# Transformer layer: gated differential and dilated attention, then a 32-expert mixture

A Trainium2 kernel in Tile, and a series of changes to it. Each change is traced through the code, then its result is given.

The kernel projects 256 tokens through weight chunks split into a high and a low part, runs differential and dilated attention from hooks placed between the projection steps, and normalises the result into x1. It then walks 32 experts in the order of SCHED: prepare gathers token rows by one-hot matmuls, way_in and way_out run the expert's two products, and add_to_y accumulates gate-weighted rows into the PSUM tiles y. Expert weights stream through ten ring slots; done frees the next load when a chunk has been consumed in the order of SEQUENCE. Work handed to later(delay, f) is emitted after that many calls of step. A tile's slot passes to the next tile of its tag once all readers of the old tile have finished; the tag "oh" of wk0, a pool made in lines left out, has one slot. A loop at the end serves experts whose tokens exceed their planned blocks.

## The kernel

This version passes the check below. Parts that the changes do not touch are left out, as marked.

~~~python
from contextlib import ExitStack
import concourse.bass as bass
import concourse.tile as tile
from concourse import mybir
from concourse._compat import with_exitstack
F32 = mybir.dt.float32
F32R = mybir.dt.float32r
BF = mybir.dt.bfloat16
I32 = mybir.dt.int32
U32 = mybir.dt.uint32
AF = mybir.ActivationFunctionType
OP = mybir.AluOpType
AX = mybir.AxisListType
PSUM = bass.MemoryType.PSUM
T = 256
D = 1024
NE = 32
ALPHA = 2.0 ** 0.25
EPS = 1e-5
LAMBDA_INIT = 0.2
NEG = -1e30
BLOCKS = {2: (64, 64), 3: (64, 64)}
BLOCKS.update({_r: (64,) for _r in (0, 1, *range(4, 18))})
BLOCKS.update({_r: (32,) for _r in range(18, NE)})
_by = {"d": [2, 3], "l": list(range(4, 18)), "s": list(range(18, NE))}
SCHED = [(r, BLOCKS[r]) for r in [0, 1] + [_by[x].pop(0) for x in "ssdssdllsllsllsllsllsllsllssss"]]
NST = 2
SEQUENCE = [(j, c) for j in (0, 1) for c in (0, 1)] + [(0, 4), (0, 5), (1, 2), (1, 3), (1, 4), (1, 5)]
SEQUENCE[2:2] = [(0, 2), (0, 3)]
for _j in range(2, NE):
    _out = [(_j - 1, 4), (_j - 1, 5)] if _j > 2 else []
    _end = [(_j, 2), (_j, 3)]
    SEQUENCE += [(_j, 0), (_j, 1)] + (_out + _end if _j < NE - 1 else _end + _out)
SEQUENCE += [(NE - 1, 4), (NE - 1, 5)]
RESIDUAL = (10, 12)
SLOT = 4112
AHEAD, PITCH = 3, 12
PARTS = (3, 6, 7, 8, 10, 12)
FILLS = [(5, 6, 1), (11, 7, 1), (12, 3, 1), (13, 2, 1), (17, 6, 1), (18, 1, 1), (18, 6, 1)]
DIL = """77 s00; 79 n00 s01; 81 n01; 82 s10; 83 t0; 84 n10 s11; 85 u0; 86 n11 s20; 88 t1 n20 s21; 89 u1; 90 n21;
    91 s30; 92 n30; 93 s31; 95 n31; 98 o0; 99 t2; 100 u2 o1; 101 t3; 102 u3 o2; 103 o3"""
VCS = (("a", 0), ("a", 2), ("a", 4), ("a", 6)), (("a", 0), ("a", 0), ("v", 0), ("v", 0))
POOLS = (82, 85, 88, 91, 94, 95, 97, 99)
C_ID, C_IO = 0, 128
C_KEY, C_POS, C_CAP, C_IOE, C_FOLD = 256, 288, 320, 352, 384
C_KEYC, C_ECOL, C_NH = 416, 417, 418
C_IO32, C_SUM = 419, 547
NCONST = 611
C_TRI, C_CC, C_SS = 0, 128, 160
NFIRST = 192
@with_exitstack
def layer(ctx: ExitStack, tc: tile.TileContext, x_tok, x_t, wmix, b_gate, lam, subln, ln, lnc, w_r, b_r, *rest):
    nc = tc.nc
    EW = rest[0:4] + rest[8:10]
    more, mask0, w_mixed, (b_down, consts, first, masks, out) = rest[4], rest[5], rest[6:8] + rest[10:12], rest[12:]
    def bcast(ap):
        return bass.AP(tensor=ap.tensor, offset=ap.offset, ap=[[0, 128]] + [list(a) for a in ap.ap])
    cp = ctx.enter_context(tc.tile_pool(name="cp", bufs=1, side="left"))
    ringa = ctx.enter_context(tc.tile_pool(name="ringa", bufs=3, side="left"))
    xp = ctx.enter_context(tc.tile_pool(name="xp", bufs=1, side="right"))
    gp = ctx.enter_context(tc.tile_pool(name="gp", bufs=1, side="right"))
    xw = [ringa.tile([128, 4, 768], F32, tag="slot", name="xw") for _ in range(2)]
    for k0, k1 in ((0, 1), (1, 2), (2, 3), (3, 4), (4, 6), (6, 8)):
        nc.sync.dma_start(xw[k0 // 4][:, k0 % 4:k0 % 4 + k1 - k0], x_t[:, k0:k1])
    x1 = xp.tile([128, 2, D], F32)
    def wchunk(i):
        w = ringa.tile([128, SLOT], F32, tag="slot", name="w")
        nc.sync.dma_start(w[:, 0:4096], wmix[i - 1] if i < 16 else w_mixed[i - 16])
        return w
    wch = {1: wchunk(1)}
    cst = cp.tile([128, NCONST], F32)
# ... lines 72 to 75 left out
    lrow = cp.tile([32, 128], F32)
    nc.sync.dma_start(lrow, ln)
    tri = cp.tile([128, 128], BF)
    ones = cp.tile([128, 128], BF)
# ... lines 80 to 83 left out
    mp = mix.enter_context(tc.tile_pool(name="mp", bufs=1, side="right"))
    ws = mix.enter_context(tc.tile_pool(name="ws", bufs=4, side="right"))
    att2 = ExitStack()
    early = ctx.enter_context(tc.tile_pool(name="ringe", bufs=1, side="left"))
    ytile = gp.tile([128, SLOT], F32R, tag="g0", name="ytile")
    g4 = gp.tile([128, SLOT], F32, tag="g1", name="vgates")[:, 0:4096].rearrange("p (i f) -> p i f", i=2)
    ap = att.enter_context(tc.tile_pool(name="ap", bufs=1, side="left"))
    sc = att2.enter_context(tc.tile_pool(name="sc", bufs=2, side="right"))
    ps1s = ExitStack()
    ps1 = ps1s.enter_context(tc.tile_pool(name="ps1", bufs=1, space=PSUM))
    cs1 = ap.tile([128, NFIRST], F32)
    nc.sync.dma_start(cs1, first)
    msk = ap.tile([128, 896], F32)
    nc.sync.dma_start(msk[:, 0:256], mask0)
    nc.sync.dma_start(msk[:, 256:], masks)
    lamt = ap.tile([128, 4, 64], F32, name="lamt")
    slg = ap.tile([128, 128], F32, name="slg")
    nc.sync.dma_start(lamt.rearrange("p a d -> p (a d)"), bcast(lam))
    nc.sync.dma_start(slg, bcast(subln))
    def small(shape, name):
        return ws.tile(shape, F32, name=name, bufs=1)
# ... lines 105 to 111 left out
    bc = mp.tile([128, D], F32, tag="bc", name="bgate")
    def slots8(names, n):
        return [mp.tile([128, 2064], F32R, tag=f"a{i}", name=x)[:, 0:2048].rearrange("p (k t) -> p k t", k=n)
                for i, x in enumerate(names)]
    xh, xl = slots8(("xh", "xl"), 8)
    def split(h, l, src, engine=nc.vector):
        nc.scalar.copy(h, src)
        engine.tensor_tensor(l, src, h.bitcast(F32), op=OP.subtract)
    warm = ps1.tile([128, 128], F32, tag="s", name="warm", bufs=2)
    for i in range(31):
        nc.tensor.matmul(warm, ones, ones, start=i == 0, stop=i == 30)
    lsum = cp.tile([128, 4], F32)
    waiting = []
    def step(f):
        f()
        for d in waiting:
            d[0] -= 1
        due = [d for d in waiting if d[0] <= 0]
        waiting[:] = [d for d in waiting if d[0] > 0]
        for d in due:
            d[1]()
    def later(delay, f):
        waiting.append([delay, f])
    def drain():
        while waiting:
            waiting.pop(0)[1]()
    CH = [0, 1, 2, 3, 4, 6, 7, 9, 10, 5, 8, 11, 12, 16, 13, 14, 15, 17, 18, 19]
    SEQ = []
    for i in CH:
        SEQ += [(i, k, 0) for k in range(8)] if i < 16 else [(i, k, c) for c in range(2) for k in range(4)]
    parts, made = {}, [0]
    def fresh():
        h = ws.tile([128, 512], F32R, tag="wh", name="wh")
        l = ws.tile([128, 512], F32R, tag="wl", name="wl")
        return h, l
    def ahead(n):
        while made[0] < min(n, len(SEQ)):
# ... lines 149 to 152 left out
            if (i, c) == (19, 0):
                if k == 0:
                    w3.append(gp.tile([128, SLOT], F32R, tag="g1", name="w3"))
                hl = [w3[0][:, (2 * k + u) * 512:(2 * k + u) * 512 + 512] for u in range(2)]
            else:
                hl = fresh()
            if i == 0:
                src = xw[k // 4][:, k % 4, T:]
            elif i < 16:
                src = wch[i][:, k * 512:k * 512 + 512]
            else:
                src = wch[i][:, c * 2048 + k * 512:c * 2048 + k * 512 + 512]
            split(*hl, src, nc.gpsimd if made[0] - 1 in POOLS else nc.vector)
            parts[i, k, c] = hl
    w3 = []
    def tile_of(x, t):
        return x[..., t * 128:t * 128 + 128]
    def turn_of(x, t):
        return x[:, t:T:2]
    def classes(x):
        return x.rearrange("p (t c i) -> p c i t", t=2, c=4)
    def three(o, ah, al, hl, k, t, first, last, of=tile_of):
        h, l = of(ah[:, k], t), of(al[:, k], t)
        n = 0
        for o in o if isinstance(o, tuple) else (o,):
            cs = slice(n, n + o.shape[1])
            n = cs.stop
            nc.tensor.matmul(o, h, hl[0][:, cs], start=first, stop=False)
            nc.tensor.matmul(o, h, hl[1][:, cs], start=False, stop=False)
            nc.tensor.matmul(o, l, hl[0][:, cs], start=False, stop=last)
    def run(i, k, c, acc, ah, al, ka, first, last, of=tile_of):
        p = CH.index(i)
        s_ = SEQ.index((i, k, c)) % 8
        if s_ == (1 if p else 5) and p + 2 < len(CH):
            wch[CH[p + 2]] = wchunk(CH[p + 2])
        ahead(8 * p + s_ + 1 + AHEAD)
        def f():
            for t in range(2):
                three(acc[t], ah, al, parts[i, k, c], ka, t, first, last, of)
        step(f)
        for hook in hooks.get((p, s_), ()):
            hook()
    hooks = {}
    def at(p, s_, f):
        hooks.setdefault((p, s_), []).append(f)
    def proj(i, of=turn_of):
        acc = [ps1.tile([128, 512], F32, tag="acc", name="acc", bufs=4) for _ in range(2)]
        for k in range(8):
            run(i, k, 0, acc, xh, xl, k, k == 0, k == 7, of)
        return acc
    def proj_qk(i):
# ... lines 204 to 206 left out
        for t in range(2):
            nc.scalar.copy(q[:, t], acc[t])
        qv = q.rearrange("p t (h e) -> p t h e", e=64)
        qT = ap.tile([128, 4, T], F32, tag="qkT", name="qT", bufs=6)
        def flip(t):
            p = ps1.tile([128, 4, 128], F32, tag="tp", name="tp", bufs=2)
            for c in range(4):
                nc.tensor.transpose(p[:, c], q[:, t, c * 128:c * 128 + 128], ident)
            nc.vector.tensor_copy(qT[:, :, t * 128:t * 128 + 128], p)
        for t in range(2):
            ra = ap.tile([128, 8, 16], F32, tag="ra", name="ra", bufs=2)
            rb = ap.tile([128, 8, 16], F32, tag="rb", name="rb", bufs=2)
# ... lines 219 to 227 left out
    def proj_v(i):
        acc = proj(i)
        v = vs[:, i > 2]
        for t in range(2):
            nc.scalar.copy(v[:, t], acc[t])
        return v
# ... lines 234 to 238 left out
                def out(t=t, u=u):
                    copy = nc.vector.tensor_copy if eng == "v" else nc.scalar.copy
                    copy(vc[g * 64:g * 64 + 64, 2 * t + u], acc[t][u * 64:u * 64 + 64])
# ... lines 242 to 245 left out
    def y_tile(i):
        return ytile[:, i * 2048:i * 2048 + 2048].rearrange("p (u k t) -> p u k t", u=2, k=4)
# ... lines 248 to 253 left out
    def lambdas():
        scr = ap.tile([128, 64], F32, tag="ya", name="scr", bufs=2)
        for j in range(2):
            nc.vector.tensor_tensor_reduce(scr, lamt[:, 2 * j], lamt[:, 2 * j + 1], scale=1.0, scalar=0.0,
                                           op0=OP.mult, op1=OP.add, accum_out=lsum[:, j:j + 1])
        nc.scalar.activation(lsum[:, 0:2], lsum[:, 0:2], AF.Exp)
        nc.vector.tensor_scalar(lsum[:, 2:3], lsum[:, 0:1], lsum[:, 1:2], LAMBDA_INIT, op0=OP.subtract, op1=OP.add)
        nc.vector.tensor_scalar(neglam, lsum[:, 2:3], -1.0, None, op0=OP.mult)
        nc.vector.tensor_scalar(slg, slg, 1.0 - LAMBDA_INIT, None, op0=OP.mult)
        nc.vector.tensor_copy(tri, cs1[:, C_TRI:C_TRI + 128])
    def head(h):
        e = sc.tile([128, 2, 384], F32, tag="e", name="e", bufs=2)
        st = sc.tile([128, 16], F32, tag="st", name="st")
        of, MASK = (slice(0, 128), slice(128, 384)), (msk[:, 256:384], msk[:, 0:256])
        def scores():
            s = [ps1.tile([128, 384], F32, tag="s", name="s", bufs=2) for _ in range(2)]
# ... lines 270 to 283 left out
        def difference():
            nc.vector.reciprocal(st[:, 12:16], st[:, 8:12])
            nc.vector.tensor_scalar(st[:, 14:16], st[:, 14:16], neglam, None, op0=OP.mult)
            for t in range(2):
                nc.vector.tensor_scalar(e[:, 1, of[t]], e[:, 1, of[t]], st[:, 14 + t:15 + t], None, op0=OP.mult)
                nc.vector.scalar_tensor_tensor(e[:, 0, of[t]], e[:, 0, of[t]], st[:, 12 + t:13 + t], e[:, 1, of[t]],
                                               op0=OP.mult, op1=OP.add)
        aT = sc.tile([128, 3, 128], F32, tag="pT", name="aT", bufs=2)
        yn = ap.tile([128, 2, 128], F32, tag="ya", name="yn", bufs=2)
        sq = sc.tile([128, 8], F32, tag="sq", name="sq")
        o = []
        def flip():
            p = ps1.tile([128, 3, 128], F32, tag="tp", name="tp", bufs=2)
            for k in range(3):
                nc.tensor.transpose(p[:, k], e[:, 0, k * 128:k * 128 + 128], ident)
            nc.scalar.copy(aT, p)
        def values():
            o.append(ps1.tile([128, 2, 128], F32, tag="s", name="o", bufs=2))
            for t in range(2):
                for k in range(1 + t):
                    nc.tensor.matmul(o[0][:, t], aT[:, t + k], va[:, k, h * 128:h * 128 + 128], start=k == 0, stop=k == t)
            for t in range(2):
                nc.scalar.activation(yn[:, t], o[0][:, t], AF.Square, accum_out=sq[:, t:t + 1])
        def norm():
            nc.vector.tensor_scalar(sq[:, 2:4], sq[:, 0:2], 1.0 / 128, EPS, op0=OP.mult, op1=OP.add)
            nc.gpsimd.tensor_tensor(sq[:, 4:6], sq[:, 2:4], mhalf.to_broadcast([128, 2]), op=OP.pow)
        def scaled():
            for t in range(2):
                nc.vector.scalar_tensor_tensor(yn[:, t], o[0][:, t], sq[:, 4 + t:5 + t], slg, op0=OP.mult, op1=OP.mult)
        def back():
            p = ps1.tile([128, 2, 128], F32, tag="tp", name="tp", bufs=2)
            for t in range(2):
                nc.tensor.transpose(p[:, t], yn[:, t], ident)
            split(ya[:, 0, h], ya[:, 1, h], p.rearrange("p a b -> p (a b)"))
# ... lines 318 to 321 left out
    SLOTS = ["e", "b", "b", "c", A, G0, A, A, "d", G1]
    NS = len(SLOTS)
    ITEMS = list(SEQUENCE)
    NORM = next(i for i in range(6 * (NE - 4), len(ITEMS)) if i % NS == SLOTS.index(G0))
    ITEMS.insert(NORM, "norm")
    chunks, src = {}, {}
    def slot(i, n):
        if i >= NORM + NS:
            i = NORM + 1 + (i - NORM - NS) % (NS - 1)
        s_ = SLOTS[i % NS]
        pool, tag = (rings[s_], "slot") if isinstance(s_, str) else s_
        return pool.tile([128, SLOT], F32, tag=tag, name="w")[:, 0:n]
    def sources(j, idx):
        if j < NST:
            return [e[j] for e in EW]
        e = bass.ds(nc.sync.value_load(idx, min_val=0, max_val=NE - 1), 1)
        return [w[e].rearrange("o p f -> (o p) f") for w in EW]
    filled, rings, ring = [0], {"e": early}, ExitStack()
    def pool(name, bufs, side, st=ring):
        return st.enter_context(tc.tile_pool(name=name, bufs=bufs, side=side, reuse_waits="tile"))
    def scores_done():
        att.close()
        rings["b"] = pool("ringb", 2, "left")
# ... lines 345 to 370 left out
    OFE = (slice(0, 256), slice(256, 640))
    def dilated_s(c, t):
        if t == 0:
            dil[c] = (sc.tile([128, 2, 640], F32, tag="e", name="ed", bufs=2),
                      sc.tile([128, 16], F32, tag="std", name="std", bufs=3))
        e, st = dil[c]
        n = 128 + 128 * t
        ss = [ps1.tile([128, n + 128], F32, tag="s", name="s", bufs=2) for _ in range(2)]
# ... lines 379 to 394 left out
    def dilated_n(c, t):
        e, st = dil[c]
        nc.vector.reciprocal(st[:, 12 + 2 * t:14 + 2 * t], st[:, 8 + 2 * t:10 + 2 * t])
        for j in range(2):
            nc.vector.tensor_scalar(e[:, j, OFE[t]], e[:, j, OFE[t]], st[:, 12 + 2 * t + j:13 + 2 * t + j], None,
                                    op0=OP.mult)
    def flips(c, js, ks):
        p = ps1.tile([128, len(js), len(ks), 128], F32, tag="tp", name="tp", bufs=2)
# ... lines 403 to 410 left out
    def dilated_t(c):
        dil[c, "T"] = sc.tile([128, 2, 5, 128], F32, tag="pT", name="eT", bufs=2)
        flips(c, (0, 1), (0, 1))
        flips(c, (0,), (2, 3, 4))
    def dilated_u(c):
        flips(c, (1,), (2, 3, 4))
    def dilated_o(c):
# ... lines 418 to 420 left out
        o = ps1.tile([128, 2, 128], F32, tag="s", name="o", bufs=2)
# ... lines 422 to 432 left out
    lncol = cp.tile([128, 2, 8], F32, name="lncol")
    def inputs():
        nc.sync.dma_start(bc, bcast(b_gate[0:D]))
        nc.sync.dma_start(x1, x_tok)
        nc.sync.dma_start(wr, w_r)
        nc.sync.dma_start(lncol, lnc)
        nc.sync.dma_start(brow, bcast(b_r))
    def router_sums():
        nc.gpsimd.tensor_tensor(wrg, wr, lncol[:, 0][:, :, None].to_broadcast([128, 8, NE]), op=OP.mult)
        p = ps1.tile([2, NE], F32, tag="s", name="gb", bufs=2)
# ... lines 443 to 446 left out
        def rows():
            p = ps1.tile([128, 2, NE], F32, tag="s", name="bw", bufs=2)
            for i in range(2):
                nc.tensor.matmul(p[:, i], ident[0:2, i:i + 1].to_broadcast([2, 128]), gb, start=True, stop=True)
            nc.vector.tensor_scalar(csr, p[:, 0], -1.0, None, op0=OP.mult)
            nc.vector.tensor_tensor(brow, brow, p[:, 1], op=OP.add)
# ... lines 453 to 478 left out
    def accs():
        a = [[ps1.tile([128, 512], F32, tag="acc", name="acc", bufs=4) for _ in range(2)] for _ in range(2)]
        return [[a[c][t] for c in range(2)] for t in range(2)]
    m = [x.rearrange("p (u k) t -> p u k t", u=2) for x in slots8(("m0", "m1"), 8)]
    def gated(b, c, acc):
# ... lines 484 to 486 left out
        def flip(t):
            p = ps1.tile([128, 4, 128], F32, tag="tp", name="tp", bufs=2)
            for k in range(4):
                nc.tensor.transpose(p[:, k], gates[t][:, 2 + c, k * 128:k * 128 + 128], ident)
            ts = slice(t * 128, t * 128 + 128)
            h = m[c][:, 0, :, ts]
            nc.scalar.activation(h, p, AF.Copy, scale=0.5)
            nc.vector.scalar_tensor_tensor(m[c][:, 1, :, ts], p, 0.5, h.bitcast(F32), op0=OP.mult, op1=OP.subtract)
# ... lines 495 to 514 left out
    bc2 = wk0.tile([128, D], F32, tag="xg0", name="bgate")
# ... lines 516 to 522 left out
    acc[1][1] = acc[1][1][:, 0:256], ps1.tile([128, 256], F32, tag="s", name="acc", bufs=2)
# ... lines 524 to 526 left out
    top = cp.tile([128, 2, 8], F32)
    tix = cp.tile([128, 2, 8], U32)
    mkb = cp.tile([128, 2, NE], BF)
    io32 = cst[:, C_IOE:C_IOE + NE]
    rg = cp.tile([128, 4, NE], F32)
    zT0 = mp.tile([128, 2, 4, 128], F32, tag="bc", name="zT0")
    oh0 = wk0.tile([128, 2, 64 * NST], F32, tag="oh", name="oh0")
    mvs = [(cp.tile([128, 2 + t, 6], F32, name=f"bns{t}"),
            cp.tile([128, 5], F32, tag="mv", name="mv", bufs=2)) for t in range(2)]
    def normed(t, c0, c1, o):
        zs = x1[:, t, c0:c1]
        nc.vector.scalar_tensor_tensor(zs, zs, ALPHA, o, op0=OP.mult, op1=OP.add)
        nc.vector.bn_stats(mvs[t][0][:, (c0 + 256) // 512 if c0 < 768 else 2], x1[:, t, c0:c1])
    def norm_end(stt, mv):
        nc.vector.bn_aggr(mv[:, 0:2], stt)
        nc.vector.tensor_scalar(mv[:, 2:3], mv[:, 1:2], EPS, None, op0=OP.add)
        nc.gpsimd.tensor_tensor(mv[:, 3:4], mv[:, 2:3], mhalf, op=OP.pow)
    def norm_shift(mv):
        nc.vector.scalar_tensor_tensor(mv[:, 4:5], mv[:, 0:1], -1.0, mv[:, 3:4], op0=OP.mult, op1=OP.mult)
    def norm_rows(t):
        mv = mvs[t][1]
        for c in range(2):
            z = x1[:, t, c * 512:c * 512 + 512]
            nc.scalar.activation(z, z, AF.Identity, bias=mv[:, 4:5], scale=mv[:, 3:4])
    def flip_rows(t, k0, n, zT):
        p = ps1.tile([128, n, 128], F32, tag="tp", name="tp", bufs=2)
        for k in range(n):
            nc.tensor.transpose(p[:, k], x1[:, t, (k0 + k) * 128:(k0 + k) * 128 + 128], ident)
        nc.scalar.copy(zT, p)
        return zT
    lp = ps1.tile([128, 4, NE], F32, tag="s", name="lp", bufs=2)
    def into(i, l, r, start=False):
        nc.tensor.matmul(lp[:, i], l, r, start=start, stop=True, skip_group_check=True)
    def logits(lt, zT, k0):
        for k in range(zT.shape[1]):
            o = lt[32 * k:32 * k + 32, :]
            nc.tensor.matmul(o, wrg[:, k0 + k], zT[:, k], start=k0 == 0, stop=k0 > 0, skip_group_check=True)
    def logits_end(t, zT=None, k0=8):
        into(t, lts, cst[:, C_FOLD:C_FOLD + NE], t == 0)
        for k in range(k0, 8):
            into(t, zT[:, k], wrg[:, k])
    def top4(t):
# ... lines 569 to 573 left out
        nc.vector.tensor_tensor(eq[:, t], io32[:, None, :].to_broadcast([128, 4, NE]),
                                tix[:, t, 0:4][:, :, None].to_broadcast([128, 4, NE]), op=OP.is_equal)
        with nc.allow_low_precision("zeros and ones"):
            nc.vector.tensor_reduce(mkb[:, t], eq[:, t].rearrange("p j e -> p e j"), axis=AX.X, op=OP.add)
    def ranks(t):
        if t:
            into(3, ones, mkb[:, 0])
        into(2 + t, tri, mkb[:, t])
    def places(t):
        nc.vector.scalar_tensor_tensor(rg[:, t], lp[:, 2 + t], 1.0, mkb[:, t], op0=OP.add, op1=OP.mult)
        nc.vector.tensor_tensor(oh0[:, t].rearrange("p (j i) -> p j i", j=NST),
                                cst[:, C_IO:C_IO + 64][:, None, :].to_broadcast([128, NST, 64]),
                                rg[:, t, 0:NST][:, :, None].to_broadcast([128, NST, 64]), op=OP.is_equal)
    def first_rows(t, ks):
        for k in ks:
            nc.tensor.matmul(xg0p[k % 4][:, k // 4], x1[:, t, k * 128:k * 128 + 128], oh0[:, t],
                             start=t == 0 and k < 4, stop=t == 1, skip_group_check=True)
    def first_out(k):
        g, b = lncol[:, 0, k:k + 1], lncol[:, 1, k:k + 1]
        if k % 2:
            nc.scalar.activation(xg0[:, k], xg0p[k % 4][:, k // 4], AF.Identity, bias=b, scale=g)
        else:
            nc.vector.tensor_scalar(xg0[:, k], xg0p[k % 4][:, k // 4], g, b, op0=OP.mult, op1=OP.add)
    assert not waiting
    ahead(len(SEQ))
    def w_o(t, c, ks, h=None):
        for k in ks:
            hl = parts[19, k, c]
            o = acc[t][c]
            if h is not None:
                o, hl = o[h], [x[:, h * 256:h * 256 + 256] for x in hl]
            three(o, m[1][:, 0], m[1][:, 1], hl, k, t, False, k == 3)
    zT1 = wk0.tile([128, 8, 128], F32, tag="xg0", name="zT1")
# ... lines 607 to 616 left out
    lt = ps1.tile([128, 128], F32, tag="acc", name="lt", bufs=4)
# ... lines 618 to 620 left out
    logits(lt, zT0[:, 1], 4)
    nc.scalar.copy(lts, lt)
    w_o(1, 1, range(2), 0)
    logits_end(0)
# ... lines 625 to 629 left out
    lt = ps1.tile([128, 128], F32, tag="acc", name="lt", bufs=4)
# ... lines 631 to 637 left out
    logits(lt, zT1[:, 4:6], 4)
    nc.scalar.copy(lts, lt)
    normed(1, 768, 1024, acc[1][1][1])
    norm_end(*mvs[1])
    flip_rows(1, 6, 2, zT1[:, 6:8])
    xg0p = [ps1.tile([128, 2, 128], F32, tag="acc", name="xgp0", bufs=4) for _ in range(4)]
# ... lines 644 to 651 left out
    xg0 = wk0.tile([128, 8, 64 * NST], F32, tag="xg0", name="xg0")
# ... lines 653 to 655 left out
    def second_rows(k):
        first_rows(1, [k])
        first_out(k)
# ... lines 659 to 662 left out
    def spread(which, i):
        p = ps1.tile([128, 512], F32, tag="tp", name="lnp", bufs=2)
        for q in range(4):
            r = 16 * which + 4 * i + q
            nc.tensor.matmul(p[:, q * 128:q * 128 + 128], ident[0:32, r:r + 1].to_broadcast([32, 128]), lrow,
                             start=True, stop=True)
        return p
    def norm_spread():
        w = chunks["norm"]
        for i in range(4):
            later(3 + 3 * i, lambda i=i: nc.scalar.copy(w[:, i * 512:i * 512 + 512], spread(1, i)))
    def onehot(rank, oh):
        for t in range(2):
            nc.vector.tensor_scalar(oh[:, t], cst[:, C_IO:C_IO + oh.shape[2]], rank[t], None, op0=OP.is_equal)
    def weighted(rank, gate, n=64):
        og = wk.tile([128, 2, 128], F32, tag="og", name="og")
        io = C_IO if n == 64 else C_IO32
        for t in range(2):
            nc.vector.tensor_scalar(og[:, t], cst[:, io:io + 128], rank[t], gate[t], op0=OP.is_equal, op1=OP.mult)
        ogT = wk.tile([128, 2, 128], F32, tag="ogT", name="ogT", bufs=3)
        def flip():
            p = ps1.tile([128, 2, 128], F32, tag="tp", name="ogp", bufs=2)
            for t in range(2):
                nc.tensor.transpose(p[:, t], og[:, t], ident)
            nc.scalar.copy(ogT, p)
        later(2, flip)
        return ogT
    xgs, rows_done = [(wk, "xg"), (wk0, "xg0")], []
    def gather(oh, n):
        xgs.append(xgs.pop(0))
        xg = xgs[-1][0].tile([128, 8, 128], F32, tag=xgs[-1][1], name="xg")
        def half(k):
            p = ps1.tile([128, 4, 128], F32, tag="tp", name="xgp", bufs=2)
            for i in range(4):
                for t in range(2):
                    nc.tensor.matmul(p[:, i, 0:n], x1[:, t, (k + i) * 128:(k + i) * 128 + 128], oh[:, t, 0:n],
                                     start=t == 0, stop=t == 1)
            assert len(rows_done) in (0, 4)
            if rows_done:
                nc.vector.tensor_copy(xg[:, k:k + 4, 0:n], p[:, :, 0:n])
                return
            for i in range(4):
                g, b = lncol[:, 0, k + i:k + i + 1], lncol[:, 1, k + i:k + i + 1]
                if i % 2:
                    nc.scalar.activation(xg[:, k + i, 0:n], p[:, i, 0:n], AF.Identity, bias=b, scale=g)
                else:
                    nc.vector.tensor_scalar(xg[:, k + i, 0:n], p[:, i, 0:n], g, b, op0=OP.mult, op1=OP.add)
        later(1, lambda: half(0))
        later(2, lambda: half(4))
        return xg
    def bias_of(w):
        bias = cp.tile([128, 16], F32, tag="bgu", name="bgu", bufs=3)
        nc.gpsimd.tensor_copy(bias, w[:, 4096:SLOT])
        return bias
    def expert_in(ws_, xg, at_, w, n, done, between=None):
        g = ps1.tile([128, 512], F32, tag="s", name="gu", bufs=2)
        m = 64 // w
        def some(k):
            for i in range(2 * m):
                e, u = divmod(i, 2)
                o = ((k + e) % 4 * 2 + u) * 512
                nc.tensor.matmul(g[i * w:i * w + w, :], xg[:, k + e, at_:at_ + w], ws_(2 * n + k // 4)[:, o:o + 512],
                                 start=k == 0, stop=k + m == 8)
        for k in range(0, 8, m):
            step(lambda: some(k))
            if done and (k + m) % 4 == 0:
                done(2 * n + k // 4)
            if between and 0 < k < 5:
                between(k + 3)
        return g
    def expert_in_end(bias, g, n, w, act, delay):
        bias = bias.rearrange("p (c n u) -> p c n u", n=2, u=2)[:, :, n]
        gt = wk.tile([128, 512], F32, tag="gt", name="gt", bufs=3)
        nc.scalar.copy(gt, g)
        def flip():
            p = ps1.tile([128, 4, 2, w], F32, tag="tp", name="gup", bufs=2)
            for c in range(4):
                to, of = p[:, c].rearrange("p u s -> p (u s)"), gt[:, c * 128:c * 128 + 128]
                if w == 64:
                    nc.tensor.transpose(to, of, ident)
                else:
                    nc.tensor.matmul(to, of, cst[:, C_SUM:C_SUM + 64], start=True, stop=True)
            h = wk.tile([128, 4, 2, w], F32, tag="h", name="h")
            a = act[:, 4 * n:4 * n + 4]
            nc.vector.tensor_tensor(h, p, bias[:, :, :, None].to_broadcast([128, 4, 2, w]), op=OP.add)
            nc.vector.tensor_scalar(h[:, :, 0], h[:, :, 0], 7.0, None, op0=OP.min)
            nc.scalar.activation(a, h[:, :, 0], AF.Sigmoid, scale=1.702)
            nc.vector.tensor_scalar(h[:, :, 1], h[:, :, 1], 7.0, -7.0, op0=OP.min, op1=OP.max)
            nc.vector.tensor_tensor(a, a, h[:, :, 0], op=OP.mult)
            nc.vector.scalar_tensor_tensor(a, h[:, :, 1], 1.0, a, op0=OP.add, op1=OP.mult)
        later(delay, flip)
    def back(d, ogT, cs, ended=None, delay=2):
        dn = wk.tile([128, 512], F32, tag="gt", name="ds_", bufs=3)
        nc.scalar.copy(dn[:, cs], d)
        def add():
            for t in range(2):
                for n in range(2):
                    rs = slice(n * 64, n * 64 + 64)
                    add_to_y(ogT[rs, t], dn[rs, cs], t, n, cs)
                if ended:
                    ended(t, cs)
        later(delay, add)
    def expert_out(ws_, act, ogT, w, done, last=False):
        m = 64 // w
        def some(d, k, cs):
            q = slice(cs.start // 256, cs.stop // 256)
            for i in range(2 * m):
                n, e = divmod(i, m)
                of = ws_(4 + (k + e) // 4).rearrange("p (q k n c) -> p k n q c", q=2, k=4, n=2)
                nc.tensor.matmul(d[i * w:i * w + w, :].rearrange("p (q c) -> p q c", c=256), act[:, k + e],
                                 of[:, (k + e) % 4, n, q], start=k == 0, stop=k + m == 8, skip_group_check=True)
        for cs in [slice(0, 256), slice(256, 512)] if last else [slice(0, 512)]:
            d = ps1.tile([128, cs.stop - cs.start], F32, tag="s", name="dn", bufs=2)
            for k in range(0, 8, m):
                step(lambda: some(d, k, cs))
                if done and cs.stop == 512 and (k + m) % 4 == 0:
                    done(4 + k // 4)
            back(d, ogT, cs, last_norm if last else None, 0 if cs.start else 2)
    y = [[ps1.tile([128, 512], F32, tag="acc", name="y", bufs=4) for _ in range(2)] for _ in range(2)]
    touched = set()
    def add_to_y(lhs, rhs, t, n, cs=slice(0, 512)):
        nc.tensor.matmul(y[t][n][:, cs], lhs, rhs, start=(t, n) not in touched, stop=False, skip_group_check=True)
        touched.add((t, n))
    def cols(a, k, j):
        return [a[:, k + t, j:j + 1] for t in range(2)]
    def rank(j, b):
        if b == 0:
            return cols(rgs, 0, j)
        r = cp.tile([128, 2], F32, tag="rk", name="rk", bufs=4)
        nc.vector.tensor_scalar(r, rgs[:, 0:2, j], 64.0 * b, None, op0=OP.subtract)
        return [r[:, t:t + 1] for t in range(2)]
    key = cp.tile([128, NE], F32)
    col = cp.tile([NE, 4], F32)
    cmp = cp.tile([NE, NE], F32)
    perm = cp.tile([NE, NE], F32)
    oc = cp.tile([128, 2, NE], F32)
    order = cp.tile([128, NE], I32)
    gw = cp.tile([128, 2, 4], F32)
    gs = cp.tile([128, 8], F32)
    rgT = cp.tile([NE, 4, 128], F32)
    rgs = cp.tile([128, 4, NE], F32)
    cap = cst[:, C_CAP:C_CAP + NE]
    cums = cp.tile([128, 2, 1 + NE], F32)
    cum = cums[:, 1]
    nov = cp.tile([128, 1], I32)
    cnt = cp.tile([128, 1], F32)
    def sort_a():
        p = ps1.tile([128, 2, NE], F32, tag="tp", name="cn", bufs=2)
        nc.tensor.matmul(p[:, 0], ones, mkb[:, 0], start=True, stop=False)
        nc.tensor.matmul(p[:, 0], ones, mkb[:, 1], start=False, stop=True)
        nc.tensor.matmul(p[0:NE, 1, 0:1], mkb[:, 0], ones[:, 0:1], start=True, stop=False)
        nc.tensor.matmul(p[0:NE, 1, 0:1], mkb[:, 1], ones[:, 0:1], start=False, stop=True)
        nc.vector.scalar_tensor_tensor(key, p[:, 0], 32.0, cst[:, C_KEY:C_KEY + NE], op0=OP.mult, op1=OP.add)
        nc.vector.tensor_copy(col[:, 3:4], p[0:NE, 1, 0:1])
# ... lines 817 to 820 left out
    def sort_b():
        p = ps1.tile([128, 2, NE], F32, tag="tp", name="po", bufs=2)
        nc.tensor.matmul(p[:, 0], cst[0:NE, C_ECOL:C_ECOL + 1].to_broadcast([NE, 128]), perm, start=True, stop=True)
        nc.tensor.matmul(p[:, 1], col[:, 3:4].to_broadcast([NE, 128]), perm, start=True, stop=True)
        nc.vector.tensor_copy(oc, p)
        nc.vector.tensor_copy(order, oc[:, 0])
    def gates_of_four():
        nc.vector.tensor_scalar(gs[:, 0:2], top[:, :, 0], -1.0, None, op0=OP.mult)
        for t in range(2):
            nc.scalar.activation(gw[:, t], top[:, t, 0:4], AF.Exp, bias=gs[:, t:t + 1], accum_out=gs[:, 2 + t:3 + t])
        nc.vector.reciprocal(gs[:, 4:6], gs[:, 2:4])
        for t in range(2):
            nc.vector.tensor_scalar(gw[:, t], gw[:, t], gs[:, 4 + t:5 + t], None, op0=OP.mult)
            nc.vector.tensor_tensor(eq[:, t], eq[:, t], gw[:, t][:, :, None].to_broadcast([128, 4, NE]), op=OP.mult)
            nc.vector.tensor_reduce(rg[:, 2 + t], eq[:, t].rearrange("p j e -> p e j"), axis=AX.X, op=OP.add)
    def sort_c():
        p = ps1.tile([NE, 4, 128], F32, tag="tp", name="prt", bufs=2)
        for j in range(4):
            nc.tensor.transpose(p[:, j], rg[:, j], ident)
        nc.vector.tensor_copy(rgT, p)
    def sort_d():
        p = ps1.tile([128, 4, NE], F32, tag="tp", name="prs", bufs=2)
        for j in range(4):
            nc.tensor.matmul(p[:, j], rgT[:, j], perm, start=True, stop=True)
        nc.vector.tensor_copy(rgs, p)
    def scale_rows():
        def part(c, i):
            rows_done.append((c, i))
            p = spread(0, 2 * i + c)
            for t in range(2):
                z = x1[:, t, c * 512:c * 512 + 512]
                nc.vector.tensor_tensor(z, z, p, op=(OP.mult, OP.add)[i])
        for c in range(2):
            for i in range(2):
                later(4 + 4 * c + 2 * i, lambda c=c, i=i: part(c, i))
    def overflow():
        ov = wk.tile([128, 4, NE], F32, tag="h", name="ov")
        nc.gpsimd.tensor_tensor(ov[:, 0], oc[:, 1], cap, op=OP.subtract)
        nc.gpsimd.tensor_scalar(ov[:, 1], ov[:, 0], 0.0, None, op0=OP.is_gt)
        for m in range(1, 4):
            nc.gpsimd.tensor_scalar(ov[:, 2], ov[:, 0], 64.0 * m, None, op0=OP.is_gt)
            nc.gpsimd.tensor_tensor(ov[:, 1], ov[:, 1], ov[:, 2], op=OP.add)
        nc.gpsimd.memset(cums, 0.0)
        nc.gpsimd.tensor_copy(cums[:, 0, 1:], ov[:, 1])
        for m in range(5):
            s = 1 << m
            a, b = cums[:, m % 2], cums[:, (m + 1) % 2]
            nc.gpsimd.tensor_copy(b[:, 1:1 + s], a[:, 1:1 + s])
            nc.gpsimd.tensor_tensor(b[:, 1 + s:], a[:, 1 + s:], a[:, 1:1 + NE - s], op=OP.add)
        nc.gpsimd.tensor_copy(nov, cum[:, NE:NE + 1])
        nc.gpsimd.memset(cnt, 0.0)
    while filled[0] < NS:
        fill()
    later(3, sort_a)
    later(1, gates_of_four)
    later(6, sort_b)
    later(7, sort_c)
    later(8, sort_d)
    later(8, overflow)
    blocks = [(j, b) for j, (_, ns) in enumerate(SCHED) for b in range(len(ns))]
    place = {(j, 0): (xg0, 64 * j) for j in range(NST)}
    def prepare(j):
        for b in range(len(SCHED[j][1])):
            if (j, b) not in place:
                oh = wk0.tile([128, 2, 128], F32, tag="oh", name="oh")
                n, found = 0, {}
                for jb in blocks[blocks.index((j, b)):]:
                    w = SCHED[jb[0]][1][jb[1]]
                    if n + w > 128:
                        break
                    onehot(rank(*jb), oh[:, :, n:n + w])
                    found[jb] = n
                    n += w
                xg = gather(oh, n)
                place.update({jb: (xg, k) for jb, k in found.items()})
    def residual(n):
        bdn = wk.tile([NE, 512], F32, tag="gt", name="bdn", bufs=3)
        nc.scalar.dma_start(bdn, b_down[:, n * 512:n * 512 + 512])
        aid = wk0.tile([128, 128], F32, tag="oh", name="aid")
        nc.vector.tensor_scalar(aid, ident, ALPHA, None, op0=OP.mult)
        for t in range(2):
            later(2 + t, lambda t=t: add_to_y(aid, x1[:, t, n * 512:n * 512 + 512], t, n))
        for t in range(2):
            later(6 + t, lambda t=t: add_to_y(rgT[:, 2 + t], bdn, t, n))
    stt = [cp.tile([128, 4, 6], F32, tag="bns2", name="bns2", bufs=2) for _ in range(2)]
    mv = [cp.tile([128, 5], F32, tag="mv", name="mv", bufs=2) for _ in range(2)]
    def last_norm(t, cs):
        q = cs.start // 256
        for n in range(2):
            nc.vector.bn_stats(stt[t][:, 2 * n + q], y[t][n][:, cs])
        if q == 1:
            norm_end(stt[t], mv[t])
            if t == 0:
                nc.gpsimd.tensor_scalar(mv[0][:, 4:5], mv[0][:, 0:1], mv[0][:, 3:4], -1.0, op0=OP.mult, op1=OP.mult)
    order_left = [x for x in ITEMS if x != "norm"]
    consumed = set()
    def done(j, c):
        consumed.add((j, c))
        while order_left and order_left[0] in consumed:
            order_left.pop(0)
            fill()
    acts, ogTs, biases = {}, {}, {}
    def way_in(j, n):
        ns = SCHED[j][1]
        if n == 0:
            biases[j] = bias_of(chunks[j, 0])
            acts[j] = [wk.tile([128, 8, w], F32, tag="act", name="act", bufs=3) for w in ns]
        for b, w in enumerate(ns):
            g = expert_in(lambda c: chunks[j, c], *place[j, b], w, n, (lambda c: done(j, c)) if b == len(ns) - 1 else None,
                          second_rows if j + n == 0 else None)
            expert_in_end(biases[j], g, n, w, acts[j][b], 2)
    def way_out(j):
        ns = SCHED[j][1]
        for b, w in enumerate(ns):
            expert_out(lambda c: chunks[j, c], acts[j][b], ogTs[j][b], w,
                       (lambda c: done(j, c)) if b == len(ns) - 1 else None, j == NE - 1)
    for j, (_, ns) in enumerate(SCHED):
        if j in RESIDUAL:
            residual(RESIDUAL.index(j))
        if j == NE - 3:
            norm_spread()
        if j + 1 < NE:
            prepare(j + 1)
        if j == RESIDUAL[0] - 1:
            scale_rows()
        way_in(j, 0)
        if j == NE - 1:
            way_in(j, 1)
        if j:
            way_out(j - 1)
        ogTs[j] = [weighted(rank(j, b), cols(rgs, 2, j), w) for b, w in enumerate(ns)]
        if j < NE - 1:
            way_in(j, 1)
    drain()
    lnt = chunks["norm"]
    n_over = nc.values_load(nov[0:1, 0:1], min_val=0, max_val=48)
    with tc.If(n_over > 0):
        with tc.For_i(0, n_over, 1):
            sel = wk.tile([128, 3, NE], F32, tag="og", name="sel")
            val = cp.tile([128, 8], F32, tag="val", name="val")
            ei = cp.tile([128, 1], I32, tag="ei", name="ei")
# ... lines 962 to 972 left out
            sr = sources(NE, ei[0:1, 0:1])
            w12 = []
            for c in range(6):
                w12.append(slot(len(ITEMS) + c, 4096 if c else SLOT))
                nc.sync.dma_start(w12[c], sr[c])
            oh = wk0.tile([128, 2, 128], F32, tag="oh", name="oh")
            rk = [val[:, 2 + t:3 + t] for t in range(2)]
            onehot(rk, oh[:, :, 0:64])
            ogT = weighted(rk, [val[:, 4 + t:5 + t] for t in range(2)])
            xg = gather(oh, 64)
            drain()
            act = wk.tile([128, 8, 64], F32, tag="act", name="act", bufs=3)
            bias = bias_of(w12[0])
            for n in range(2):
                expert_in_end(bias, expert_in(w12.__getitem__, xg, 0, 64, n, None), n, 64, act, 1)
            expert_out(w12.__getitem__, act, ogT, 64, None)
            drain()
            nc.vector.tensor_scalar(cnt, cnt, 1.0, None, op0=OP.add)
    way_out(NE - 1)
    drain()
    def out_piece(t, c0, c1):
        nc.sync.dma_start(out[t, :, c0:c1], x1[:, t, c0:c1])
# ... lines 995 to 1013 left out
def _layout(inputs):
# ... lines 1015 to 1022 left out
    def half(w):
        return w.reshape(4, 128, 2, 512).transpose(1, 2, 0, 3).reshape(128, 4096)
# ... lines 1025 to 1038 left out
    for c in range(1, 4):
        a[f"wg{c}"] = gu[:, c]
    dn = inputs["w_down"][0].reshape(NE, 2, 4, 128, 2, 2, 256).transpose(1, 0, 3, 5, 2, 4, 6).reshape(2, NE, 128, 4096)
    for c in range(2):
        a[f"wd{c}"] = dn[c]
    a["b_down"] = inputs["b_down"][0]
    c = np.zeros((128, NCONST), np.float32)
# ... lines 1046 to 1063 left out
    c[:NE, C_ECOL] = e
    c[:, C_POS:C_POS + NE] = [r for r, _ in SCHED]
    c[:, C_NH] = -0.5
    c[:, C_FOLD:C_FOLD + NE] = p[:, None] % NE == p[None, :NE]
    c[:, C_CAP:C_CAP + NE] = [sum(n) for _, n in SCHED]
    a["consts"], a["wg4"], a["first"] = c[:, 0:C_IO32], c[:, C_IO32:], f
    m = np.full((128, 896), NEG, np.float32)
# ... lines 1071 to 1080 left out
_ARGS = ["x_tok", "x_t", "wmix", "b_gate", "lam", "subln", "ln", "lnc", "w_r", "b_r"] + [
    f"wg{c}" for c in range(8)] + [f"wd{c}" for c in range(4)] + ["b_down", "consts", "first", "masks"]
def kernel(**inputs):
# ... lines 1084 to 1089 left out
    for name in _ARGS:
        a = np.ascontiguousarray(laid[name])
        arrays[f"in_{name}_dram"] = a
        args.append(nc.dram_tensor(f"in_{name}_dram", a.shape, mybir.dt.from_np(a.dtype), kind="ExternalInput").ap())
    args.append(nc.dram_tensor("out_0_dram", (2, 128, D), F32, kind="ExternalOutput").ap())
# ... lines 1095 to 1102 left out
~~~

## The check

Each version is built for the chip and then run in the instruction-level simulator with its race detector on. The run must end, and the outputs must be finite and agree with the reference within bounds. A version can fail by a data race (a PSUM bank conflict among them), a semaphore race, a deadlock, NaN or inf, wrong values, a read of memory that it has not written, or a refusal by the build. The simulator fills memory that was never written with NaN and refuses most reads of bytes that still belong to an earlier tile. Tile gives a tile its slot at its first write; tiles of one tag take their slots in the order in which the code first writes them, while other ready work may be reordered; a deadlock over slots is found when the kernel is built.

## Change 1, to the kernel above

~~~diff
--- before.py
+++ after.py
@@ -32,7 +32,7 @@
     _end = [(_j, 2), (_j, 3)]
     SEQUENCE += [(_j, 0), (_j, 1)] + (_out + _end if _j < NE - 1 else _end + _out)
 SEQUENCE += [(NE - 1, 4), (NE - 1, 5)]
-RESIDUAL = (10, 12)
+RESIDUAL = 10
 SLOT = 4112
 AHEAD, PITCH = 3, 12
 PARTS = (3, 6, 7, 8, 10, 12)
@@ -60,7 +60,7 @@
     xp = ctx.enter_context(tc.tile_pool(name="xp", bufs=1, side="right"))
     gp = ctx.enter_context(tc.tile_pool(name="gp", bufs=1, side="right"))
     xw = [ringa.tile([128, 4, 768], F32, tag="slot", name="xw") for _ in range(2)]
-    for k0, k1 in ((0, 1), (1, 2), (2, 3), (3, 4), (4, 6), (6, 8)):
+    for k0, k1 in ((0, 1), (1, 2), (2, 4), (4, 6), (6, 8)):
         nc.sync.dma_start(xw[k0 // 4][:, k0 % 4:k0 % 4 + k1 - k0], x_t[:, k0:k1])
     x1 = xp.tile([128, 2, D], F32)
     def wchunk(i):
@@ -935,13 +935,13 @@
             expert_out(lambda c: chunks[j, c], acts[j][b], ogTs[j][b], w,
                        (lambda c: done(j, c)) if b == len(ns) - 1 else None, j == NE - 1)
     for j, (_, ns) in enumerate(SCHED):
-        if j in RESIDUAL:
-            residual(RESIDUAL.index(j))
+        if RESIDUAL <= j < RESIDUAL + 2:
+            residual(j - RESIDUAL)
         if j == NE - 3:
             norm_spread()
         if j + 1 < NE:
             prepare(j + 1)
-        if j == RESIDUAL[0] - 1:
+        if j == RESIDUAL - 1:
             scale_rows()
         way_in(j, 0)
         if j == NE - 1:
~~~

The change runs the two residual calls at positions 10 and 11 instead of 10 and 12, and joins two of the first loads into xw into one. Two things are to be checked: whether aid in the wk0 "oh" slot stays intact until its delayed add_to_y matmuls when prepare follows residual, and whether the joined transfer fills exactly xw[0][:, 2:4] from x_t[:, 2:4].

In `SCHED` positions 10 to 14 have widths 32, 64, 64, 32, 64. `prepare` packs 10 with 11 and 12 with 13, 96 columns each, since another 64 would pass 128. So `prepare(12)`, called at j = 11, opens a new `oh`. Just before it, `residual(1)` has written `aid` into that slot. Its readers come from `later(2 + t, ...)`, steps 2 and 3 of `way_in(11, 0)`; `half(0)`, delayed by 1, comes at step 1.

`onehot` cannot write `oh` until both `aid` matmuls have read. They stand behind the matmuls of `half(0)`, and `tc.manual_schedule()`, in the lines left out, keeps the tensor engine's instructions in the order written. `half(0)` reads `oh`, which closes the circle. Reads of `chunks[11, 0]`, item 64 in `SLOTS[4]`, wait behind it too, so the load after `done(11, 0)` finds all three ringa slots held.

For (2, 4), `k0 // 4` is 0 and the slice is 2:4, so `xw[0][:, 2:4]` is filled exactly. The build stops at `oh`.

Verdict: it deadlocks.

Result: the version deadlocked.

~~~text
DeadlockException: Deadlock detected!
Tile oh_4657 (needed by I-4658, InstTensorScalarPtr from kernel.py::676) is waiting for a slot of tag 'oh' (without tag= or offset=, a tile's tag is its name) of pool 'wk0' (bufs=1); all of that tag's slots are held by aid_4655.
Tile w_4709 (needed by I-4710, InstDMACopy from kernel.py::363) is waiting for a slot of tag 'slot' of pool 'ringa' (bufs=3); all of that tag's slots are held by w_4479, w_4514, w_4524.
If the tiles on a line above must be live at the same time, raise bufs= for their tag or give some of them another tag.
  line 1095, in kernel: with tile.TileContext(nc) as tc:
~~~

## Change 2, to the kernel above

~~~diff
--- before.py
+++ after.py
@@ -37,8 +37,8 @@
 AHEAD, PITCH = 3, 12
 PARTS = (3, 6, 7, 8, 10, 12)
 FILLS = [(5, 6, 1), (11, 7, 1), (12, 3, 1), (13, 2, 1), (17, 6, 1), (18, 1, 1), (18, 6, 1)]
-DIL = """77 s00; 79 n00 s01; 81 n01; 82 s10; 83 t0; 84 n10 s11; 85 u0; 86 n11 s20; 88 t1 n20 s21; 89 u1; 90 n21;
-    91 s30; 92 n30; 93 s31; 95 n31; 98 o0; 99 t2; 100 u2 o1; 101 t3; 102 u3 o2; 103 o3"""
+DIL = """77 s00; 79 n00 s01; 81 n01; 82 s10; 83 t0; 84 n10 u0 s11; 86 n11 s20; 88 t1 n20 s21; 89 u1; 90 n21 s30;
+    92 n30 s31; 94 n31; 98 o0; 99 t2; 100 u2 o1; 101 t3; 102 u3 o2; 103 o3"""
 VCS = (("a", 0), ("a", 2), ("a", 4), ("a", 6)), (("a", 0), ("a", 0), ("v", 0), ("v", 0))
 POOLS = (82, 85, 88, 91, 94, 95, 97, 99)
 C_ID, C_IO = 0, 128
@@ -60,7 +60,7 @@
     xp = ctx.enter_context(tc.tile_pool(name="xp", bufs=1, side="right"))
     gp = ctx.enter_context(tc.tile_pool(name="gp", bufs=1, side="right"))
     xw = [ringa.tile([128, 4, 768], F32, tag="slot", name="xw") for _ in range(2)]
-    for k0, k1 in ((0, 1), (1, 2), (2, 3), (3, 4), (4, 6), (6, 8)):
+    for k0, k1 in ((0, 1), (1, 2), (2, 4), (4, 6), (6, 8)):
         nc.sync.dma_start(xw[k0 // 4][:, k0 % 4:k0 % 4 + k1 - k0], x_t[:, k0:k1])
     x1 = xp.tile([128, 2, D], F32)
     def wchunk(i):
~~~

The change moves several dilated attention steps in DIL to other positions, and joins two of the first loads into xw into one. Two things are to be checked: whether each dilated_s call that opens a class takes an "e" slot whose former class has had its last flips, and whether the joined transfer fills exactly xw[0][:, 2:4] from x_t[:, 2:4].

`dilated_s(c, 0)` takes a tile of tag "e" with `bufs=2`, so class 2 follows class 0 in its slot and class 3 follows class 1. The readers that end a class's use of it are `t` and `u`, which call `flips`. In the new list `t0` stands at 83, `u0` at 84 and `s20` at 86; `t1` stands at 88, `u1` at 89 and `s30` at 90. Both reopenings come after the last flips. `s00` and `s10` have no class in front of them and keep 77 and 82.

The moved steps also keep their inputs: every `n` follows its `s` (`s30` 90, `n30` 92, `s31` 92, `n31` 94), and `t0` at 83 follows `n01` at 81. `u0` at 84 follows `t0`, which makes `dil[c, "T"]`.

The load pairs cover 0 to 8 without a gap. For (2, 4), `k0 // 4` is 0, `k0 % 4` is 2 and `k1 - k0` is 2, so `xw[0][:, 2:4]` receives `x_t[:, 2:4]`. The pair stays inside one tile, and `split` for k = 2 and 3 reads those bytes after that transfer.

Verdict: it passes the check.

Result: the version passed the check.

## Change 3, to the kernel above

~~~diff
--- before.py
+++ after.py
@@ -32,7 +32,7 @@
     _end = [(_j, 2), (_j, 3)]
     SEQUENCE += [(_j, 0), (_j, 1)] + (_out + _end if _j < NE - 1 else _end + _out)
 SEQUENCE += [(NE - 1, 4), (NE - 1, 5)]
-RESIDUAL = (10, 12)
+RESIDUAL = 10
 SLOT = 4112
 AHEAD, PITCH = 3, 12
 PARTS = (3, 6, 7, 8, 10, 12)
@@ -935,13 +935,13 @@
             expert_out(lambda c: chunks[j, c], acts[j][b], ogTs[j][b], w,
                        (lambda c: done(j, c)) if b == len(ns) - 1 else None, j == NE - 1)
     for j, (_, ns) in enumerate(SCHED):
-        if j in RESIDUAL:
-            residual(RESIDUAL.index(j))
+        if RESIDUAL <= j < RESIDUAL + 2:
+            residual(j - RESIDUAL)
         if j == NE - 3:
             norm_spread()
         if j + 1 < NE:
             prepare(j + 1)
-        if j == RESIDUAL[0] - 1:
+        if j == RESIDUAL - 1:
             scale_rows()
         way_in(j, 0)
         if j == NE - 1:
~~~

The change makes RESIDUAL a single number, so that the two residual calls run at positions 10 and 11 instead of 10 and 12. Two things are to be checked: whether aid in the wk0 "oh" slot stays intact until its delayed add_to_y matmuls when prepare follows residual, and whether bdn keeps its "gt" slot until its own delayed add_to_y matmuls.

Position 12 starts a gather of its own: `prepare` packs 10 and 11 as 32 + 64, and a further 64 would pass 128. Hence `prepare(12)` at j = 11 writes a new `oh`. With `RESIDUAL <= j < RESIDUAL + 2`, `residual(1)` runs at j = 11 as well, directly before it, and fills the same slot with `aid`. The emitted order is then `aid`, `oh`, `half(0)` at step 1, and the two reads of `aid` at steps 2 and 3.

`oh` waits for the release of `aid`; the release waits for those two matmuls; they follow `half(0)` on the tensor engine, where `tc.manual_schedule()`, in the lines left out, keeps the order written; `half(0)` waits for `oh`. No member can move. The rest of `chunks[11, 0]` is read behind `half(0)` too, so its ringa slot is not freed for the next load.

`bdn` is one of three "gt" tiles and is read at steps 6 and 7. The next "gt" write, in `expert_in_end`, follows all eight steps of `way_in(11, 0)`, so `bdn` stays intact. The circle over "oh" remains.

Verdict: it deadlocks.

Result: the version deadlocked.

~~~text
DeadlockException: Deadlock detected!
Tile oh_4658 (needed by I-4659, InstTensorScalarPtr from kernel.py::676) is waiting for a slot of tag 'oh' (without tag= or offset=, a tile's tag is its name) of pool 'wk0' (bufs=1); all of that tag's slots are held by aid_4656.
Tile w_4710 (needed by I-4711, InstDMACopy from kernel.py::363) is waiting for a slot of tag 'slot' of pool 'ringa' (bufs=3); all of that tag's slots are held by w_4480, w_4515, w_4525.
If the tiles on a line above must be live at the same time, raise bufs= for their tag or give some of them another tag.
  line 1095, in kernel: with tile.TileContext(nc) as tc:
~~~

## Change 4, on top of change 2

~~~diff
--- before.py
+++ after.py
@@ -23,7 +23,7 @@
 BLOCKS.update({_r: (64,) for _r in (0, 1, *range(4, 18))})
 BLOCKS.update({_r: (32,) for _r in range(18, NE)})
 _by = {"d": [2, 3], "l": list(range(4, 18)), "s": list(range(18, NE))}
-SCHED = [(r, BLOCKS[r]) for r in [0, 1] + [_by[x].pop(0) for x in "ssdssdllsllsllsllsllsllsllssss"]]
+SCHED = [(r, BLOCKS[r]) for r in [0, 1] + [_by[x].pop(0) for x in "sssdsssdssllsllsllslllslllslls"]]
 NST = 2
 SEQUENCE = [(j, c) for j in (0, 1) for c in (0, 1)] + [(0, 4), (0, 5), (1, 2), (1, 3), (1, 4), (1, 5)]
 SEQUENCE[2:2] = [(0, 2), (0, 3)]
@@ -32,7 +32,7 @@
     _end = [(_j, 2), (_j, 3)]
     SEQUENCE += [(_j, 0), (_j, 1)] + (_out + _end if _j < NE - 1 else _end + _out)
 SEQUENCE += [(NE - 1, 4), (NE - 1, 5)]
-RESIDUAL = (10, 12)
+RESIDUAL = 10
 SLOT = 4112
 AHEAD, PITCH = 3, 12
 PARTS = (3, 6, 7, 8, 10, 12)
@@ -697,7 +697,6 @@
                 for t in range(2):
                     nc.tensor.matmul(p[:, i, 0:n], x1[:, t, (k + i) * 128:(k + i) * 128 + 128], oh[:, t, 0:n],
                                      start=t == 0, stop=t == 1)
-            assert len(rows_done) in (0, 4)
             if rows_done:
                 nc.vector.tensor_copy(xg[:, k:k + 4, 0:n], p[:, :, 0:n])
                 return
@@ -751,33 +750,31 @@
             nc.vector.tensor_tensor(a, a, h[:, :, 0], op=OP.mult)
             nc.vector.scalar_tensor_tensor(a, h[:, :, 1], 1.0, a, op0=OP.add, op1=OP.mult)
         later(delay, flip)
-    def back(d, ogT, cs, ended=None, delay=2):
+    def back(d, ogT, n, cs, ended=None, delay=2):
         dn = wk.tile([128, 512], F32, tag="gt", name="ds_", bufs=3)
-        nc.scalar.copy(dn[:, cs], d)
+        nc.scalar.copy(dn[:, cs], d[:, cs])
         def add():
             for t in range(2):
-                for n in range(2):
-                    rs = slice(n * 64, n * 64 + 64)
-                    add_to_y(ogT[rs, t], dn[rs, cs], t, n, cs)
+                add_to_y(ogT[:, t], dn[:, cs], t, n, cs)
                 if ended:
-                    ended(t, cs)
+                    ended(t, n, cs)
         later(delay, add)
     def expert_out(ws_, act, ogT, w, done, last=False):
-        m = 64 // w
-        def some(d, k, cs):
+        m = 128 // w
+        def some(d, k, n, cs):
+            of = ws_(4 + n).rearrange("p (q k c) -> p k q c", q=2, k=8)
             q = slice(cs.start // 256, cs.stop // 256)
-            for i in range(2 * m):
-                n, e = divmod(i, m)
-                of = ws_(4 + (k + e) // 4).rearrange("p (q k n c) -> p k n q c", q=2, k=4, n=2)
-                nc.tensor.matmul(d[i * w:i * w + w, :].rearrange("p (q c) -> p q c", c=256), act[:, k + e],
-                                 of[:, (k + e) % 4, n, q], start=k == 0, stop=k + m == 8, skip_group_check=True)
-        for cs in [slice(0, 256), slice(256, 512)] if last else [slice(0, 512)]:
-            d = ps1.tile([128, cs.stop - cs.start], F32, tag="s", name="dn", bufs=2)
-            for k in range(0, 8, m):
-                step(lambda: some(d, k, cs))
-                if done and cs.stop == 512 and (k + m) % 4 == 0:
-                    done(4 + k // 4)
-            back(d, ogT, cs, last_norm if last else None, 0 if cs.start else 2)
+            for i in range(m):
+                nc.tensor.matmul(d[i * w:i * w + w, cs].rearrange("p (q c) -> p q c", c=256), act[:, k + i],
+                                 of[:, k + i, q], start=k == 0, stop=k + m == 8, skip_group_check=True)
+        for n in range(2):
+            d = ps1.tile([128, 512], F32, tag="s", name="dn", bufs=2)
+            for cs in [slice(0, 256), slice(256, 512)] if last and n else [slice(0, 512)]:
+                for k in range(0, 8, m):
+                    step(lambda: some(d, k, n, cs))
+                if done:
+                    done(4 + n)
+                back(d, ogT, n, cs, last_norm if last else None, 0 if last and n else 2)
     y = [[ps1.tile([128, 512], F32, tag="acc", name="y", bufs=4) for _ in range(2)] for _ in range(2)]
     touched = set()
     def add_to_y(lhs, rhs, t, n, cs=slice(0, 512)):
@@ -844,15 +841,15 @@
             nc.tensor.matmul(p[:, j], rgT[:, j], perm, start=True, stop=True)
         nc.vector.tensor_copy(rgs, p)
     def scale_rows():
+        rows_done.append(1)
         def part(c, i):
-            rows_done.append((c, i))
             p = spread(0, 2 * i + c)
             for t in range(2):
                 z = x1[:, t, c * 512:c * 512 + 512]
                 nc.vector.tensor_tensor(z, z, p, op=(OP.mult, OP.add)[i])
         for c in range(2):
             for i in range(2):
-                later(4 + 4 * c + 2 * i, lambda c=c, i=i: part(c, i))
+                later(1 + 4 * c + 2 * i, lambda c=c, i=i: part(c, i))
     def overflow():
         ov = wk.tile([128, 4, NE], F32, tag="h", name="ov")
         nc.gpsimd.tensor_tensor(ov[:, 0], oc[:, 1], cap, op=OP.subtract)
@@ -902,13 +899,12 @@
             later(2 + t, lambda t=t: add_to_y(aid, x1[:, t, n * 512:n * 512 + 512], t, n))
         for t in range(2):
             later(6 + t, lambda t=t: add_to_y(rgT[:, 2 + t], bdn, t, n))
-    stt = [cp.tile([128, 4, 6], F32, tag="bns2", name="bns2", bufs=2) for _ in range(2)]
+    stt = [cp.tile([128, 3, 6], F32, tag="bns2", name="bns2", bufs=2) for _ in range(2)]
     mv = [cp.tile([128, 5], F32, tag="mv", name="mv", bufs=2) for _ in range(2)]
-    def last_norm(t, cs):
-        q = cs.start // 256
-        for n in range(2):
-            nc.vector.bn_stats(stt[t][:, 2 * n + q], y[t][n][:, cs])
-        if q == 1:
+    def last_norm(t, n, cs):
+        i = n + cs.start // 256
+        nc.vector.bn_stats(stt[t][:, i], y[t][n][:, cs])
+        if i == 2:
             norm_end(stt[t], mv[t])
             if t == 0:
                 nc.gpsimd.tensor_scalar(mv[0][:, 4:5], mv[0][:, 0:1], mv[0][:, 3:4], -1.0, op0=OP.mult, op1=OP.mult)
@@ -935,13 +931,13 @@
             expert_out(lambda c: chunks[j, c], acts[j][b], ogTs[j][b], w,
                        (lambda c: done(j, c)) if b == len(ns) - 1 else None, j == NE - 1)
     for j, (_, ns) in enumerate(SCHED):
-        if j in RESIDUAL:
-            residual(RESIDUAL.index(j))
+        if RESIDUAL <= j < RESIDUAL + 2:
+            residual(j - RESIDUAL)
         if j == NE - 3:
             norm_spread()
         if j + 1 < NE:
             prepare(j + 1)
-        if j == RESIDUAL[0] - 1:
+        if j == RESIDUAL - 1:
             scale_rows()
         way_in(j, 0)
         if j == NE - 1:
~~~

The change reorders SCHED, moves the second residual, splits expert_out by output half instead of contraction half, and sets rows_done when scale_rows is called. Two things are to be checked: whether the wd0 and wd1 layout built in _layout matches the new rearrange of ws_(4 + n), and whether every gather half that finds rows_done set reads x1 rows already scaled and shifted.

`_layout`, which the diff leaves alone, reshapes `w_down` to (NE, 2, 4, 128, 2, 2, 256) and transposes by (1, 0, 3, 5, 2, 4, 6). So `wd{c}` holds contraction half c, and a partition's 4096 values run in the order q, k of 4, n of 2, 256 columns. The new code reads `ws_(4 + n)` as "p (q k c) -> p k q c" with k = 8, taking the chunk as output half n. Values 256 to 511 of `wd0` are k = 0, n = 1: contraction rows 0 to 127 for output half 1. They are now multiplied with `act[:, 1]`, rows 128 to 255, and added to half 0.

At j = 9 `prepare(10)` queues `half(0)` and `half(4)` for steps 1 and 2. `scale_rows` then sets `rows_done` at once, but its parts run at steps 1, 3, 5 and 7, the first one after `half(0)`. Both halves skip scale and bias on rows not yet scaled, and the assert is gone.

The second fault touches experts 10 to 12; the first meets every expert, from `way_out(0)` on, so y is wrong throughout.

Verdict: it gives wrong values.

Result: the version gave wrong values.

~~~text
output 0 (1, 256, 1024): relative error 3.195e-01 (under 2e-2 is asked for); farthest at (0, 204, 222): -0.5978623032569885 for -5.465554237365723
~~~

## Change 5, on top of change 2

~~~diff
--- before.py
+++ after.py
@@ -23,7 +23,7 @@
 BLOCKS.update({_r: (64,) for _r in (0, 1, *range(4, 18))})
 BLOCKS.update({_r: (32,) for _r in range(18, NE)})
 _by = {"d": [2, 3], "l": list(range(4, 18)), "s": list(range(18, NE))}
-SCHED = [(r, BLOCKS[r]) for r in [0, 1] + [_by[x].pop(0) for x in "ssdssdllsllsllsllsllsllsllssss"]]
+SCHED = [(r, BLOCKS[r]) for r in [0, 1] + [_by[x].pop(0) for x in "sssdsssdssllsllsllslllslllslls"]]
 NST = 2
 SEQUENCE = [(j, c) for j in (0, 1) for c in (0, 1)] + [(0, 4), (0, 5), (1, 2), (1, 3), (1, 4), (1, 5)]
 SEQUENCE[2:2] = [(0, 2), (0, 3)]
@@ -32,7 +32,7 @@
     _end = [(_j, 2), (_j, 3)]
     SEQUENCE += [(_j, 0), (_j, 1)] + (_out + _end if _j < NE - 1 else _end + _out)
 SEQUENCE += [(NE - 1, 4), (NE - 1, 5)]
-RESIDUAL = (10, 12)
+RESIDUAL = 10
 SLOT = 4112
 AHEAD, PITCH = 3, 12
 PARTS = (3, 6, 7, 8, 10, 12)
@@ -935,14 +935,14 @@
             expert_out(lambda c: chunks[j, c], acts[j][b], ogTs[j][b], w,
                        (lambda c: done(j, c)) if b == len(ns) - 1 else None, j == NE - 1)
     for j, (_, ns) in enumerate(SCHED):
-        if j in RESIDUAL:
-            residual(RESIDUAL.index(j))
+        if j == RESIDUAL - 1:
+            scale_rows()
+        if RESIDUAL <= j < RESIDUAL + 2:
+            residual(j - RESIDUAL)
         if j == NE - 3:
             norm_spread()
         if j + 1 < NE:
             prepare(j + 1)
-        if j == RESIDUAL[0] - 1:
-            scale_rows()
         way_in(j, 0)
         if j == NE - 1:
             way_in(j, 1)
@@ -951,6 +951,7 @@
         ogTs[j] = [weighted(rank(j, b), cols(rgs, 2, j), w) for b, w in enumerate(ns)]
         if j < NE - 1:
             way_in(j, 1)
+    way_out(NE - 1)
     drain()
     lnt = chunks["norm"]
     n_over = nc.values_load(nov[0:1, 0:1], min_val=0, max_val=48)
@@ -973,7 +974,7 @@
             sr = sources(NE, ei[0:1, 0:1])
             w12 = []
             for c in range(6):
-                w12.append(slot(len(ITEMS) + c, 4096 if c else SLOT))
+                w12.append(slot(6 + c, 4096 if c else SLOT))
                 nc.sync.dma_start(w12[c], sr[c])
             oh = wk0.tile([128, 2, 128], F32, tag="oh", name="oh")
             rk = [val[:, 2 + t:3 + t] for t in range(2)]
~~~

The change reorders SCHED, moves the second residual and scale_rows, adds a way_out(NE - 1) before the overflow loop, and gives w12 other slots. Two things are to be checked: whether y receives the product of expert NE - 1 exactly once over the whole kernel, and whether the slots from slot(6 + c) hold no chunk that is still to be read.

In the loop `way_out(j - 1)` covers experts 0 to 30. Expert NE - 1 is served by the `way_out(NE - 1)` after the overflow loop, which the diff keeps, and now also by the one added before `drain()`. Each call builds a fresh `d` from `acts[NE - 1]`, copies it to `dn`, and `add` multiplies it by `ogTs[NE - 1]` into y. `touched` already holds every (t, n), so `start` is false and both calls accumulate. y receives that expert's gated output twice for every token in its block. `last_norm` runs again after the second addition, so the final mean and variance come from the doubled sum.

`slot(6 + c)` gives `SLOTS` entries 6, 7, 8, 9, 0, 1: two of ringa, "d", G1, "e" and one of "b". Chunks (31, 4) and (31, 5) are items 191 and 192, mapped to entries 2 and 3. Ringb has two slots; the one of (30, 5) is free after `way_out(30)`, and G0 with "norm" is not used. No chunk still to be read is displaced.

The output is off for the tokens of expert NE - 1.

Verdict: it gives wrong values.

Result: the version gave wrong values.

~~~text
output 0 (1, 256, 1024): relative error 2.118e-02 (under 2e-2 is asked for); farthest at (0, 20, 1022): 0.179387167096138 for -1.6437855958938599
~~~

## Change 6, to the kernel above

~~~diff
--- before.py
+++ after.py
@@ -23,7 +23,7 @@
 BLOCKS.update({_r: (64,) for _r in (0, 1, *range(4, 18))})
 BLOCKS.update({_r: (32,) for _r in range(18, NE)})
 _by = {"d": [2, 3], "l": list(range(4, 18)), "s": list(range(18, NE))}
-SCHED = [(r, BLOCKS[r]) for r in [0, 1] + [_by[x].pop(0) for x in "ssdssdllsllsllsllsllsllsllssss"]]
+SCHED = [(r, BLOCKS[r]) for r in [0, 1] + [_by[x].pop(0) for x in "sssdsssdssllsllsllslllslllslls"]]
 NST = 2
 SEQUENCE = [(j, c) for j in (0, 1) for c in (0, 1)] + [(0, 4), (0, 5), (1, 2), (1, 3), (1, 4), (1, 5)]
 SEQUENCE[2:2] = [(0, 2), (0, 3)]
~~~

The change reorders the experts in SCHED, which alters how prepare packs their blocks into gathers, and leaves RESIDUAL at (10, 12). Two things are to be checked: whether aid in the wk0 "oh" slot stays intact until its delayed add_to_y matmuls when prepare follows residual, and whether each gather half runs before the first or after the last part of scale_rows.

The new string gives positions 9 to 15 the widths (64, 64), 32, 32, 64, 64, 32, 64. `prepare` packs 10, 11 and 12 into 128 columns, then 13 with 14. So `prepare(13)`, called at j = 12, opens an `oh`. `RESIDUAL` holds 12, so `residual(1)` has just written `aid` into that slot. Its matmuls are due at steps 2 and 3 of `way_in(12, 0)`, while `half(0)` of the gather is due at step 1.

`oh` needs the slot of `aid`; `aid` needs its two matmuls; these come after `half(0)` on the tensor engine, where `tc.manual_schedule()`, in the lines left out, keeps the order written; `half(0)` needs `oh`. Behind `half(0)` also stand reads of `chunks[12, 0]`, item 70 in `SLOTS[0]`, the single slot of ringe, so the load after `done(12, 0)` cannot start.

The gather of `prepare(10)` at j = 9 runs its halves at steps 1 and 2, before the parts of `scale_rows` at 4, 6, 8 and 10. The next gather comes at j = 12, after all four, so that order holds. The build ends in the "oh" circle.

Verdict: it deadlocks.

Result: the version deadlocked.

~~~text
DeadlockException: Deadlock detected!
Tile oh_4777 (needed by I-4778, InstTensorScalarPtr from kernel.py::676) is waiting for a slot of tag 'oh' (without tag= or offset=, a tile's tag is its name) of pool 'wk0' (bufs=1); all of that tag's slots are held by aid_4775.
Tile w_4829 (needed by I-4830, InstDMACopy from kernel.py::363) is waiting for a slot of tag 'slot' of pool 'ringe' (bufs=1); all of that tag's slots are held by w_4607.
If the tiles on a line above must be live at the same time, raise bufs= for their tag or give some of them another tag.
  line 1095, in kernel: with tile.TileContext(nc) as tc:
~~~
